# A change to a kernel

A Trainium2 kernel in raw Bass. Each change is traced through the code before it is run; then its result is given, and at the end why.

## The inputs

From the reference program:

~~~python
D_MODEL = 2048
BATCH = 1
SEQ = 256
DEPTH = 1
CHUNK = 64
N_MEM = 256
POOL_WINDOWS = (2, 4, 8, 16)
POOL_GROUPS = len(POOL_WINDOWS)
POOL_WIDTH = D_MODEL
POOL_GROUP_DIM = POOL_WIDTH // POOL_GROUPS
SSD_EXPAND = 2
SSD_INNER = SSD_EXPAND * D_MODEL
SSD_HEAD_DIM = 64
SSD_HEADS = SSD_INNER // SSD_HEAD_DIM
SSD_GROUPS = 8
SSD_STATE = 128
SSD_CONV = 4
SSD_CONV_DIM = SSD_INNER + 2 * SSD_GROUPS * SSD_STATE
N_BRANCH = 2
IN_COLS = POOL_WIDTH + SSD_INNER + SSD_CONV_DIM + SSD_HEADS + N_BRANCH * D_MODEL
X_HEADS = 4
X_HEAD_DIM = 128
X_WIDTH = X_HEADS * X_HEAD_DIM
D_FF = 5632
EPS = 1e-6
kernel_name = "hybrid_pool_ssd_macaron_sandwich_block"
~~~

The reference program's inputs, by name, type and shape:

~~~text
x: float32 [1, 256, 2048]
mem: float32 [1, 256, 2048]
ffn1_pre_g: float32 [1, 2048]
ffn1_w1: float32 [1, 2048, 5632]
ffn1_w3: float32 [1, 2048, 5632]
ffn1_w2: float32 [1, 5632, 2048]
ffn1_post_g: float32 [1, 2048]
mix_pre_g: float32 [1, 2048]
w_in: float32 [1, 2048, 16448]
b_gate: float32 [1, 4096]
pool_w: float32 [1, 4, 512, 512]
pool_scale: float32 [1, 2048]
w_pool_out: float32 [1, 2048, 2048]
conv_w: float32 [1, 4, 6144]
conv_b: float32 [1, 6144]
dt_bias: float32 [1, 64]
a_log: float32 [1, 64]
d_skip: float32 [1, 64]
ssd_norm_g: float32 [1, 4096]
w_ssd_out: float32 [1, 4096, 2048]
w_mix_out: float32 [1, 2048, 2048]
mix_post_g: float32 [1, 2048]
xattn_pre_g: float32 [1, 2048]
mem_norm_g: float32 [1, 2048]
w_q: float32 [1, 2048, 512]
w_k: float32 [1, 2048, 512]
w_v: float32 [1, 2048, 512]
w_xo: float32 [1, 512, 2048]
xattn_post_g: float32 [1, 2048]
ffn2_pre_g: float32 [1, 2048]
ffn2_w1: float32 [1, 2048, 5632]
ffn2_w3: float32 [1, 2048, 5632]
ffn2_w2: float32 [1, 5632, 2048]
ffn2_post_g: float32 [1, 2048]
~~~

## The kernel

This version passes the check below. Parts that the changes do not touch are left out, as marked.

~~~python
from contextlib import ExitStack
import concourse.bass as bass
from concourse import mybir
ALU = mybir.AluOpType
ACT = mybir.ActivationFunctionType
F32 = mybir.dt.float32
F32R = mybir.dt.float32r
BF16 = mybir.dt.bfloat16
AX = mybir.AxisListType
P = 128
RING = 4
AHEAD = 3
CK = 2
NCOL = 512
# ... lines 15 to 21 left out
def hybrid_block(nc, x, mem, ffn1_pre_g, ffn1_w1, ffn1_w3, ffn1_w2, ffn1_post_g, mix_pre_g, w_in, b_gate,
# ... lines 23 to 26 left out
    _, S, D = x.shape
    DFF = ffn1_w1.shape[2]
    INNER = w_ssd_out.shape[1]
    CONV = conv_w.shape[2]
    HEADS = dt_bias.shape[1]
    GROUPS = (CONV - INNER) // 2 // P
    HPG = HEADS // GROUPS
    T = S // P
    KD = D // P
    M = NCOL // P
    NJ = D // NCOL
    NP = DFF // NCOL
    CD = KD // CK
    CF = DFF // P // CK
    CI = INNER // P // CK
# ... lines 42 to 83 left out
    def first(name):
        return jobs[name][1]
# ... lines 86 to 92 left out
    def row_count(name):
        return 1 + [n for n in row_users if slot(n) == slot(name)].index(name)
    areas = {0: [], 1: []}
    for q in range(4):
        areas[q % 2].append(("pre0", q))
    areas[0] += [("hidden", 0, NP - 1)]
    for q in range(4):
        areas[q % 2].append(("pre1", q))
# ... lines 101 to 108 stand in the diff
    areas[1] += ["score1", "probT1"]
    for q in range(4):
        areas[q % 2].append(("pre3", q))
    areas[0] += [("hidden", 1, NP - 1)]
    def use(k, name):
        return areas[k].index(name) + 1
    split_kinds = ("pre0", "pre1", "pre2", "pre3", "hidden", "merged", "mem")
    splits = {k: [n for n in areas[k] if isinstance(n, tuple) and n[0] in split_kinds] for k in (0, 1)}
    def high_use(k, name):
        return sum(1 if n[0] in ("hidden", "merged") else 2 for n in splits[k][:splits[k].index(name) + 1])
    with ExitStack() as ctx:
        def at(name, kb, shape, dt=F32):
            return nc.alloc_sbuf_tensor_at(name, shape, dt, offset=BASE + int(kb * KB))
# ... lines 122 to 124 left out
        res = at("res", 48, [P, T, D])
        uh = at("uh", 64, [P, KD, S], F32R)
        ul = at("ul", 80, [P, KD, S], F32R)
        hidh = at("hidh", 96, [P, DFF // P, S], F32R)
# ... lines 129 to 135 stand in the diff
        mixl = at("mixl", 112, [P, KD, S], F32R)
        poolh = at("poolh", 128, [P, M, S], F32R)
        pooll = at("pooll", 132, [P, M, S], F32R)
# ... lines 139 to 145 left out
        yn = at("yn", 96, [P, INNER // P, S])
# ... lines 147 to 152 left out
        csb = at("csb", 152, [P, HPG, T, P])
        xc = at("xc", 160, [P, M, S])
        X = at("X", 164, [P, T, NCOL])
# ... lines 156 to 161 stand in the diff
        dtw = at("dtw", 184, [P, 8, HEADS])
        DTR, AB, EX, LG = 0, 2, 4, 6
        cst = at("cst", 168, [P, P])
# ... lines 165 to 169 left out
        ynh = at("ynh", 128, [P, INNER // P, S], F32R)
        ynl = at("ynl", 96, [P, INNER // P, S], F32R)
        sig_b = at("sig_b", 160, [P, T, D])
        memh = at("memh", 96, [P, KD, S], F32R)
# ... lines 174 to 179 stand in the diff
        prob = at("prob", 156, [P, T, X_HEADS, S])
        probT = at("probT", 164, [P, T, X_HEADS, S])
        oh = at("oh", 172, [P, M, S], F32R)
# ... lines 183 to 188 left out
        cols = at("cols", 205.5, [P, 368])
# ... lines 190 to 198 left out
        G_COL = {"pre0": 0, "pre1": KD, "pre2": 2 * KD, "pre3": 3 * KD, "mem": 4 * KD}
        PS_COL, NG_COL, CW_COL, CB_COL = 5 * KD, 6 * KD, 8 * KD, 8 * KD + 192
        J = ctx.enter_context(nc.psum_tensor("J", [P, 2, T, NCOL], F32))
        A = ctx.enter_context(nc.psum_tensor("A", [P, 2, T, NCOL], F32))
# ... lines 203 to 206 left out
        def area(k):
            return A[:, k].rearrange("p t (a n) -> p (t a) n", n=S)
        cs_dram = nc.dram_tensor("cs_dram", [T, HEADS, P], F32).ap()
        def sem(name):
            return ctx.enter_context(nc.semaphore(name))
# ... lines 212 to 218 left out
        t_ready = [sem("t_ready0"), sem("t_ready1")]
        t_high = [sem("t_high0"), sem("t_high1")]
        t_moved = [sem("t_moved0"), sem("t_moved1")]
# ... lines 222 to 230 left out
        turned_ready = sem("turned_ready")
        hid_loaded = sem("hid_loaded")
# ... lines 233 to 257 left out
        gated = sem("gated")
        y_squares = sem("y_squares")
# ... lines 260 to 266 stand in the diff
        max_ready = sem("max_ready")
        probs = sem("probs")
# ... lines 269 to 273 left out
        o_high = sem("o_high")
        o_low = sem("o_low")
# ... lines 276 to 288 stand in the diff
            return before + name[-1]
        HALVES = {("down", 0, NJ - 1): 3, "v": 1, ("xo", NJ - 1): CX, ("down", 1, NJ - 1): 3}
        def half(name):
            return list(HALVES).index(name) + 1
        def panel(w, k, col):
            return w[k * CK * P:(k + 1) * CK * P, col].rearrange("(k p) n -> p k n", p=P)
        C1 = D + INNER
# ... lines 296 to 299 left out
        def _(sp):
            sp.dma_start(ident[:], identity).then_inc(ident_loaded, 16)
            chunk = [0]
            def load(src, i=None, per=0, view=None, top=False):
                c = chunk[0]
                r = c % RING
                if i is not None or c >= RING:
                    sp.wait_ge(low, lin(c - RING + 1, i, per))
                if top and i is not None:
                    sp.sem_inc(panels, 1)
                dst = raw[:, r] if view is None else view(r)
                sp.dma_start(dst, src).then_inc(loaded[r], 16)
# ... lines 312 to 378 left out
            for n in range(2 * T):
                t, c = n // 2, slice(n % 2 * D // 2, (n % 2 + 1) * D // 2)
# ... lines 381 to 384 left out
        def _(pool):
            def load_row(name, src, i=None):
# ... lines 387 to 399 stand in the diff
                        load_row(("down", f, o), g[0:1, bass.ds(i * (2 * NCOL) + o * NCOL, NCOL)], i)
            for n, g in enumerate((mix_pre_g, xattn_pre_g, ffn2_pre_g, mem_norm_g, pool_scale)):
                pool.dma_start(rows[(n + 1) * KD:(n + 2) * KD, 0, :], g[0].rearrange("(b p) -> b p", p=P)).then_inc(rows_loaded, 16)
            pool.dma_start(rows[6 * KD:8 * KD, 0, :], ssd_norm_g[0].rearrange("(b p) -> b p", p=P)).then_inc(rows_loaded, 16)
# ... lines 404 to 415 left out
            pool.wait_ge(t_moved[1], use(1, "csT"))
# ... lines 417 to 419 left out
            def load_csb(g):
                for t in range(T):
                    pool.dma_start(csb[:, :, t, :], cs_dram[t:t + 1, bass.ds(g * HPG, HPG), :].to_broadcast([P, HPG, P])).then_inc(csb_loaded, 16)
# ... lines 423 to 436 stand in the diff
            move_turned(1)
            down_rows(1, ffn2_post_g)
        @block.tensor
        def _(pe):
            chunk = [0]
            def take(i=None, per=0):
                c = chunk[0]
                pe.wait_ge(high, lin(c + 1, i, per))
                pe.wait_ge(low, lin(c + 1, i, per))
                chunk[0] += 1
                return c % RING
            def claim(name, i=None, per=1):
                n = number(name)
                if n >= 2:
                    pe.wait_ge(evacuated[n % 2], lin(n // 2, i, per))
            def token_chunks(name, xh, xl, ks, last_k, i=None, per=0, before=None):
                o = tok(slot(name))
                for k in ks:
                    if before is not None:
                        before(k)
                    r = take(i, per)
                    for kk in range(CK):
                        for t in range(T):
                            a, b = xh[:, k * CK + kk, t * P:(t + 1) * P], xl[:, k * CK + kk, t * P:(t + 1) * P]
                            nc.tensor.matmul(o[:, t], b, wh[:, r, kk], start=(k == 0 and kk == 0), stop=False)
                            nc.tensor.matmul(o[:, t], a, wh[:, r, kk], start=False, stop=False)
                            mm = nc.tensor.matmul(o[:, t], a, wl[:, r, kk], start=False,
                                                  stop=(k == last_k and kk == CK - 1))
                    mm.then_inc(used, 1)
# ... lines 466 to 495 left out
            def claim_area(k, name, i=None, per=1):
                n = use(k, name) - 1
                if n >= 1:
                    pe.wait_ge(t_moved[k], lin(n, i, per))
            def turn(k, src):
                o = area(k)
                for m in range(M):
                    for t in range(T):
                        tr = nc.tensor.transpose(o[:, m, t * P:(t + 1) * P], src[:, t, m * P:(m + 1) * P], ident[:])
                tr.then_inc(t_ready[k], 1)
# ... lines 506 to 513 left out
            def turn_halves(n, qs):
                for t in range(T):
                    for q in qs:
# ... lines 517 to 519 left out
                        for m in range(M):
                            c = slice(q * NCOL + m * P, q * NCOL + (m + 1) * P)
                            tr = nc.tensor.transpose(area(q % 2)[:, m, t * P:(t + 1) * P], res[:, t, c], ident[:])
# ... lines 523 to 530 left out
            def turn_rows():
                pe.wait_ge(rows_loaded, 16 * 9)
                widths = (P, 96, 96, 48)
                for n, wd in enumerate(widths):
                    tr = nc.tensor.transpose(J[:, 1, 0, sum(widths[:n]):sum(widths[:n + 1])], rows[0:wd, n, :], ident[0:wd, 0:wd])
                tr.then_inc(cols_ready, 1)
            def ffn(f):
                def turn_hidden():
                    pe.wait_ge(evacuated[slot(("up", f, 0))], moved(("up", f, NP - 1)))
                    claim_area(0, ("hidden", f, NP - 1))
                    turn(0, hid)
# ... lines 542 to 585 left out
            feature_chunks("pin0", uh, ul, range(0, 2), CD - 1, before=pre_wait(1))
            turn_halves(1, (2, 3))
            feature_chunks("pin0", uh, ul, range(2, 7), CD - 1, before=pre_wait(1))
            pe.wait_ge(normed, 2)
            claim_area(0, "rbc")
            nc.tensor.matmul(A[:, 0, 0, 0:S], ones[:], diag[:].rearrange("p t n -> p (t n)"), start=True, stop=True).then_inc(t_ready[0], 1)
            feature_chunks("pin0", uh, ul, range(7, CD), CD - 1, before=pre_wait(1))
# ... lines 593 to 609 left out
            for t in range(T):
                tr = nc.tensor.transpose(A[:, 1, 0, t * HEADS:(t + 1) * HEADS], dt_rows[:, t * P:(t + 1) * P], ident[0:HEADS, 0:HEADS])
            tr.then_inc(t_ready[1], 1)
# ... lines 613 to 618 left out
            nc.tensor.matmul(A[:, 1, 1, 0:HEADS], upper[:], small[:, AV], start=True, stop=True).then_inc(t_ready[1], 1)
            feature_chunks("pin1", uh, ul, range(7, CD), CD - 1)
            claim_area(1, "csT")
            nc.tensor.transpose(A[:, 1, 0, 0:P], small[:, CS:CS + T].rearrange("p t h -> p (t h)"), ident[:]).then_inc(t_ready[1], 1)
# ... lines 623 to 636 left out
            def cb(half, pair):
# ... lines 638 to 643 left out
                mm.then_inc(t_ready[1], 1)
            claim("B1")
            feature_chunks("B1", uh, ul, range(0, 5), CD - 1)
            cb(0, 0)
            feature_chunks("B1", uh, ul, range(5, 6), CD - 1)
# ... lines 649 to 658 stand in the diff
                claim(("x", 0), i)
                if i is None:
                    feature_chunks(("x", 0), uh, ul, range(0, 5), CD - 1, i, per)
                    cb(1, 0)
                    feature_chunks(("x", 0), uh, ul, range(5, 6), CD - 1, i, per)
# ... lines 664 to 675 stand in the diff
                tr.then_inc(t_ready[0], 1)
                token_chunks(("z", 0), uh, ul, range(5, CD), CD - 1, i, per)
                pe.wait_ge(w_ready, lin(1, i, 1))
                pe.wait_ge(xdt_ready, lin(1, i, 1))
                claim_area(1, ("Y", 0), i)
# ... lines 681 to 685 left out
                mm.then_inc(t_ready[1], 1)
            group()
            with pe.Fori(1, GROUPS) as g:
                group(g)
# ... lines 690 to 699 stand in the diff
                claim_area(0, ("merged", j))
# ... lines 701 to 726 stand in the diff
            feature_chunks("k", memh, meml, range(7, CD), CD - 1)
            claim("q")
            feature_chunks("q", uh, ul, range(0, 2), CD - 1, before=pre_wait(2))
            turn_res(2, (2, 3))
            feature_chunks("q", uh, ul, range(2, CD), CD - 1, before=pre_wait(2))
            claim("v")
            token_chunks("v", memh, meml, range(0, 1), CD - 1)
            pe.wait_ge(evacuated[slot("k")], moved("k"))
            pe.wait_ge(evacuated[slot("q")], moved("q"))
            for t in range(T):
# ... lines 737 to 739 left out
                mm.then_inc(t_ready[t], 1)
            token_chunks("v", memh, meml, range(1, 7), CD - 1)
            pe.wait_ge(probs_scaled, T)
            for mt in range(T):
                claim_area(mt, f"probT{mt}")
                for h in range(X_HEADS):
                    for t in range(T):
                        tr = nc.tensor.transpose(area(mt)[:, h, t * P:(t + 1) * P], prob[:, t, h, mt * P:(mt + 1) * P], ident[:])
                tr.then_inc(t_ready[mt], 1)
            last_by_half("v", memh, meml, CD)
            claim("attend")
            for mt in range(T):
                pe.wait_ge(t_moved[mt], use(mt, f"probT{mt}"))
# ... lines 753 to 772 left out
        def _(act):
            at_chunk = [0]
            act.dma_start(rows[0:KD, 0, :], ffn1_pre_g[0].rearrange("(b p) -> b p", p=P)).then_inc(first_row_loaded, 16)
            def advance(i=None, per=0):
                c = at_chunk[0] + AHEAD
                at_chunk[0] += 1
                if c < NCH:
                    r = c % RING
                    act.wait_ge(loaded[r], lin(16 * (c // RING + 1), i, 16 * per // RING))
                    if i is not None or c >= RING:
                        act.wait_ge(used, lin(c - RING + 1, i, per))
                    nc.scalar.activation(wh[:, r], raw[:, r], ACT.Copy).then_inc(high, 1)
            def to(n, i=None, per=0):
                assert at_chunk[0] <= n, (at_chunk[0], n)
                while at_chunk[0] < n:
                    advance(i, per)
            def done(i=None, per=0):
                act.wait_ge(used, lin(at_chunk[0], i, per))
            def first_split(r):
                act.wait_ge(loaded[r], 16)
                nc.scalar.activation(wh[:, r], raw[:, r], ACT.Copy).then_inc(high, 1)
# ... lines 794 to 822 left out
            def split_area(k, name, gain, dst):
                act.wait_ge(t_ready[k], use(k, name))
                for m in range(M):
                    a = nc.scalar.activation(dst[:, m], area(k)[:, m], ACT.Copy, scale=cols[:, gain + m:gain + m + 1])
                    if m % 2 == 1:
                        a.then_inc(t_high[k], 1)
# ... lines 829 to 905 left out
            act.wait_ge(t_moved[1], use(1, "dt"))
            nc.scalar.activation(dtw[:, EX:EX + T], dtw[:, DTR:DTR + T], ACT.Abs).then_inc(dt_func, 1)
            act.wait_ge(dt_func, 2)
            nc.scalar.activation(dtw[:, EX:EX + T], dtw[:, EX:EX + T], ACT.Exp, scale=-1.0).then_inc(dt_func, 1)
# ... lines 910 to 912 left out
            def pool_high(g):
# ... lines 914 to 916 left out
                nc.scalar.activation(poolh[:], win_a[:], ACT.Copy).then_inc(pooled_high, 1)
# ... lines 918 to 935 left out
            def conv_silu(name, dst, n, i=None, per=0):
                act.wait_ge(conv_done, lin(CONVS.index(name) + 1, i, 1))
                nc.scalar.activation(dst, dst, ACT.Silu).then_inc(n, 1)
# ... lines 939 to 954 left out
            def finish_square(g0, i=None):
                act.wait_ge(gated, lin(g0 + 1, i, 1))
                for t in range(T):
                    sq = nc.scalar.activation(zs[:, t], yb[:, t], ACT.Square, accum_out=ssq_res[:, t:t + 1])
                sq.then_inc(y_squares, 1)
            def finish_z(g0, i=None):
# ... lines 961 to 979 stand in the diff
                at_chunk[0] = c0
                per = 2 * CD
                if i is not None:
                    finish_z(0, i - 1)
                to(c0 + 2, i, per)
                if i is not None:
                    finish_square(0, i - 1)
                to(c0 + 3, i, per)
                if i is not None:
                    root(g_root + 1, i - 1)
# ... lines 990 to 1005 stand in the diff
                to(c0 + 2 * CD, i, per)
            group()
            with act.Fori(1, GROUPS) as g:
                group(g)
            c0 = first(("gate_b", 0))
            at_chunk[0] = c0
            finish_z(GROUPS - 1)
            to(c0 + 2)
            finish_square(GROUPS - 1)
# ... lines 1015 to 1025 stand in the diff
                nc.scalar.activation(sig_b[:, :, j * NCOL:(j + 1) * NCOL], sig_b[:, :, j * NCOL:(j + 1) * NCOL],
                                     ACT.Sigmoid).then_inc(gate_ready, 1)
                if j < NJ - 1:
                    for b in range(3 * j, min(3 * j + 3, GROUPS)):
                        to(end(("gate_b", j)) + 2 + b - 3 * j)
# ... lines 1031 to 1039 stand in the diff
                if t >= 1:
                    act.wait_ge(mem_squares, t)
                nc.scalar.activation(mem_junk[:], memx[:, t], ACT.Square, accum_out=ssq_res[:, t:t + 1]).then_inc(mem_squares, 1)
                to(at_chunk[0] + 1)
            next_root()
            for j in range(NJ):
# ... lines 1046 to 1055 stand in the diff
            pre_high(2, 1)
            to(end("k"))
            done()
            nc.scalar.activation(kT[:], feat(slot("k")), ACT.Copy).then_inc(evacuated[slot("k")], 1)
# ... lines 1060 to 1068 left out
            nc.scalar.activation(qT[:], feat(slot("q")), ACT.Copy).then_inc(evacuated[slot("q")], 1)
# ... lines 1070 to 1079 left out
            for mt in range(T):
                act.wait_ge(t_ready[mt], use(mt, f"probT{mt}"))
                nc.scalar.activation(probT[:, mt], area(mt), ACT.Copy).then_inc(t_moved[mt], 1)
            to(end("v"))
            act.wait_ge(half_done, half("v"))
            nc.scalar.activation(V[:, 0], tok(slot("v"))[:, 0], ACT.Copy).then_inc(v_moved, 1)
            done()
            nc.scalar.activation(V[:, 1], tok(slot("v"))[:, 1], ACT.Copy).then_inc(v_moved, 1)
            act.wait_ge(v_moved, T)
            act.sem_inc(evacuated[slot("v")], 1)
            for b in range(2):
                act.wait_ge(attended, b + 1)
                nc.scalar.activation(oh[:, 2 * b:2 * b + 2], feat(slot("attend"))[:, 2 * b:2 * b + 2], ACT.Copy).then_inc(o_high, 1)
# ... lines 1093 to 1105 left out
        def _(dve):
# ... lines 1107 to 1109 left out
            def link(ins):
                steps[0] += 1
                ins.then_inc(step, 1)
                dve.wait_ge(step, lin(steps[0], *loop))
            def advance(i=None, per=0):
                c = at_chunk[0] + AHEAD
                at_chunk[0] += 1
                if c < NCH:
                    r = c % RING
                    dve.wait_ge(high, lin(c + 1, i, per))
                    nc.vector.tensor_tensor(wl[:, r], raw[:, r], wh[:, r].bitcast(F32), ALU.subtract).then_inc(low, 1)
            def to(n, i=None, per=0):
                assert at_chunk[0] <= n, (at_chunk[0], n)
                while at_chunk[0] < n:
                    advance(i, per)
            def done(i=None, per=0):
# ... lines 1126 to 1165 left out
            def post_halves(n, name, factor, between=lambda q: None):
# ... lines 1167 to 1169 left out
                for t in range(T):
                    ap = slice(t, t + 1)
                    dve.wait_ge(half_squares, T * HALF_NORMS.index(n) + t + 1)
                    link(nc.vector.tensor_reduce(ssum[:, ap], ssq_job[:, t], AX.X, ALU.add))
                    nc.vector.tensor_scalar(sv[:, ap], ssum[:, ap], f / D, f * EPS, ALU.mult, ALU.add).then_inc(var_ready, 1)
# ... lines 1175 to 1195 left out
            def low_area(k, name, gain, hi, dst):
                for m in range(M):
                    if m % 2 == 0:
                        dve.wait_ge(t_high[k], high_use(k, name) - 1 + m // 2)
                    l = nc.vector.scalar_tensor_tensor(out=dst[:, m], in0=area(k)[:, m], scalar=cols[:, gain + m:gain + m + 1],
                                                       in1=hi[:, m].bitcast(F32), op0=ALU.mult, op1=ALU.subtract)
                l.then_inc(t_moved[k], 1)
            def pre_low(n, q):
                low_area(q % 2, (f"pre{n}", q), G_COL[f"pre{n}"] + q * M, uh[:, q * M:(q + 1) * M], ul[:, q * M:(q + 1) * M])
            def pre_root(n):
                dve.wait_ge(res_squares, squares_before(n) + T)
                roots[0] += 1
                nc.vector.tensor_scalar(sv, ssq_res, 1.0 / D, EPS, ALU.mult, ALU.add).then_inc(var_ready, 1)
                dve.wait_ge(root_ready, roots[0])
            def pre_norm_behind(n, first_splits=lambda r: None):
# ... lines 1211 to 1219 left out
                if n == 0:
                    dve.wait_ge(cols_ready, 3)
                    nc.vector.tensor_copy(cols[:, KD:], J[:, 1, 0, KD:368]).then_inc(cols_ready, 1)
                advance()
                pre_root(n)
                if n != 1:
                    nc.vector.reciprocal(sr_u, ss).then_inc(normed, 1)
                else:
                    link(nc.vector.reciprocal(sr_u, ss))
# ... lines 1229 to 1242 stand in the diff
                        h, l = (in_blocks(x[:, bass.ds(i * M, M), t * P:(t + 1) * P]) for x in (hidh, hidl))
                        o = nc.vector.tensor_tensor(l, hraw_blocks(t), h.bitcast(F32), ALU.subtract)
                    o.then_inc(hid_low, 1)
                def last_low():
                    dve.wait_ge(t_high[0], high_use(0, ("hidden", f, NP - 1)))
                    sl = slice((NP - 1) * M, NP * M)
                    nc.vector.tensor_tensor(hidl[:, sl], area(0), hidh[:, sl].bitcast(F32), ALU.subtract).then_inc(t_moved[0], 1)
                def pair(i=None):
# ... lines 1251 to 1253 left out
                    if i is not None:
                        hidden_low(i - 1)
                    to(c0 + 2 * CD, i, 2 * CD)
                    done(i, 2 * CD)
                    dve.wait_ge(evacuated[slot(g)], lin(moved(g), i, 1))
                    for t in range(T):
                        h = nc.vector.scalar_tensor_tensor(out=hid[:, t], in0=tok(slot(u))[:, t], scalar=sr_u[:, t:t + 1],
# ... lines 1261 to 1270 stand in the diff
                to(d0 + 2)
                last_low()
# ... lines 1273 to 1276 left out
            nc.vector.tensor_copy(cols[:, 0:KD], J[:, 0, 0, 0:KD]).then_inc(cols_ready, 1)
# ... lines 1278 to 1282 left out
            def pool_window(g):
                done()
                nc.vector.tensor_tensor(pool_x[:], feat(slot(f"pin{g}")), rbc[:].unsqueeze(1).to_broadcast([P, M, S]),
                                        ALU.mult).then_inc(evacuated[slot(f"pin{g}")], 1)
# ... lines 1287 to 1290 left out
                src = pool_x
                for n in range(g + 1):
                    dst = (win_a, win_b)[n % 2]
# ... lines 1294 to 1296 left out
                    src = dst
# ... lines 1298 to 1300 left out
                nc.vector.tensor_tensor(win_a[:], win_b[:], pool_x[:], ALU.subtract).then_inc(pooled_ready, 1)
            def pool_low(g):
                dve.wait_ge(pooled_high, g + 1)
                nc.vector.tensor_tensor(pooll[:], win_a[:], poolh[:].bitcast(F32), ALU.subtract).then_inc(pooled_low, 1)
# ... lines 1305 to 1313 left out
            def conv_in(name, i=None, per=0):
                done(i, per)
                o = bc_in if i is None and isinstance(name, str) else x_in
                nc.vector.tensor_tensor(o[:], feat(slot(name)), rbc[:].unsqueeze(1).to_broadcast([P, M, S]),
                                        ALU.mult).then_inc(evacuated[slot(name)], 1)
                dve.wait_ge(evacuated[slot(name)], lin(moved(name), i, 1))
# ... lines 1320 to 1398 left out
            with dve.Fori(0, NJ) as j:
# ... lines 1400 to 1410 left out
                dve.sem_inc(evacuated[slot(("gate_a", 0))], 1)
# ... lines 1412 to 1414 left out
                nc.vector.tensor_tensor(F[:, :, bass.ds(j * NCOL, NCOL)], tok(slot(("pool_out", 0))), sig_a[:],
                                        ALU.mult).then_inc(merged, 1)
                dve.wait_ge(merged, j + 1)
                dve.sem_inc(evacuated[slot(("pool_out", 0))], 1)
# ... lines 1419 to 1423 left out
            def cb_masked(half, pair):
                dve.wait_ge(t_ready[1], use(1, ("cb", 2 * half + pair)))
# ... lines 1426 to 1430 left out
                l.then_inc(t_moved[1], 1)
# ... lines 1432 to 1440 left out
            def finish_gate(g0, i=None):
                dve.wait_ge(t_ready[1], lin(use(1, ("Y", g0)), i, 1))
                nc.vector.tensor_tensor(yb[:], A[:, 1], yb[:], ALU.add).then_inc(t_moved[1], 1)
                dve.wait_ge(t_moved[1], lin(use(1, ("Y", g0)), i, 1))
                dve.wait_ge(evacuated[slot(("z", 0))], lin(moved(("z", g0)), i, 1))
                nc.vector.tensor_tensor(yb[:], yb[:], zs[:], ALU.mult).then_inc(gated, 1)
            def finish_var(g0, i=None):
                dve.wait_ge(y_squares, lin(g0 + 1, i, 1))
                nc.vector.tensor_scalar(sv, ssq_res, 1.0 / WG, EPS, ALU.mult, ALU.add).then_inc(var_ready, 1)
            def finish_scale(g0, i=None):
                dve.wait_ge(root_ready, lin(g_root + g0 + 1, i, 1))
                link(nc.vector.reciprocal(sr, ss))
# ... lines 1453 to 1458 stand in the diff
            step0 = steps[0]
            def group(i=None):
# ... lines 1461 to 1463 left out
                steps[0] = step0 if i is None else step0 + FIRST_STEPS
                loop[0], loop[1] = i, GROUP_STEPS
                if i is None:
                    dve.wait_ge(used, c0)
                    dve.wait_ge(t_moved[1], use(1, ("cb", 1)))
# ... lines 1469 to 1483 left out
                if i is None:
                    dve.wait_ge(t_moved[1], use(1, ("cb", 3)))
                dve.wait_ge(csb_loaded, lin(16 * T, i, 16 * T))
                for h in range(HPG):
# ... lines 1488 to 1492 left out
                    if i is None and h == HPG // 2 - 1:
# ... lines 1494 to 1497 left out
                to(c0 + CD + 4, i, per)
                dve.wait_ge(exp_ready, lin(1, i, 1))
# ... lines 1500 to 1506 stand in the diff
                link(nc.vector.tensor_tensor(heads(yb[:]), heads(X[:]),
                                             d_bc[:, dt_sl].unsqueeze(1).unsqueeze(3).to_broadcast([P, T, HPG, HEAD_DIM]), ALU.mult))
# ... lines 1509 to 1511 left out
            with dve.Fori(1, GROUPS) as g:
# ... lines 1513 to 1517 left out
            c0 = first(("gate_b", 0))
            at_chunk[0] = c0
            to(c0 + 1)
            finish_gate(GROUPS - 1)
            to(c0 + 3)
            finish_var(GROUPS - 1)
            to(c0 + 4)
# ... lines 1525 to 1532 stand in the diff
                done()
                row_wait(name)
                for t in range(T):
                    b = nc.vector.scalar_tensor_tensor(out=sig_b[:, t, j * NCOL:(j + 1) * NCOL], in0=tok(slot(name))[:, t],
                                                       scalar=sr_u[:, t:t + 1], in1=row_bc[:, slot(name)], op0=ALU.mult, op1=ALU.add)
                b.then_inc(gate_biased, 1)
                dve.wait_ge(gate_biased, NJ + j + 1)
                dve.sem_inc(evacuated[slot(name)], 1)
                if j < NJ - 1:
# ... lines 1542 to 1547 stand in the diff
                                        ALU.subtract).then_inc(t_moved[0], 1)
# ... lines 1549 to 1556 stand in the diff
                sg = sig_b[:, :, j * NCOL:(j + 1) * NCOL]
                Fj = F[:, :, j * NCOL:(j + 1) * NCOL]
# ... lines 1559 to 1564 stand in the diff
            dve.wait_ge(mem_squares, T)
# ... lines 1566 to 1577 stand in the diff
            pre_low(2, 1)
            to(end("k") + 2)
            pre_low(2, 2)
# ... lines 1581 to 1584 left out
            nc.vector.tensor_scalar(sr_q, sr_u, float(P) ** -0.5, None, ALU.mult).then_inc(normed, 1)
            to(first("v") + 1)
            dve.wait_ge(normed, 3)
            for t in range(T):
                n = slice(t * X_HEADS, (t + 1) * X_HEADS)
                dve.wait_ge(t_ready[t], use(t, f"score{t}"))
                link(nc.vector.tensor_reduce(smax[:, 0, n], area(t), AX.X, ALU.max))
                nc.vector.tensor_scalar(smax[:, 1, n], smax[:, 0, n], sr_q[:, t:t + 1], -1.0, ALU.mult, ALU.mult).then_inc(max_ready, 1)
            for t in range(T):
# ... lines 1594 to 1597 left out
                dve.sem_inc(t_moved[t], 1)
                link(nc.vector.reciprocal(smax[:, 3, n], smax[:, 2, n]))
                nc.vector.tensor_tensor(prob[:, t], prob[:, t], smax[:, 3, n].unsqueeze(2).to_broadcast([P, X_HEADS, S]),
                                        ALU.mult).then_inc(probs_scaled, 1)
# ... lines 1602 to 1642 left out
~~~

## The check

Each version is built for the chip and then run in the instruction-level simulator with its race detector on. The run must end, and the outputs must be finite and agree with the reference within bounds. A version can fail by a data race, a semaphore race, a deadlock, NaN or inf, wrong values, a read of memory that it has not written, or a refusal by the build. The simulator fills memory that was never written with NaN and refuses most reads of bytes that still belong to an earlier tile. The race detector takes semaphore waits and drains, with what follows from them, as order. Queue order serves between TensorE's matmuls and transposes, except in the row-tile case below; on another engine it does not order a compute instruction's write after an earlier compute instruction's read, whatever the distance. It also counts as data races, when nothing orders them, two engines on one PSUM bank and 32-partition quadrant, reads included; two matmuls from different row tiles of one tiling mode into one bank and quadrant; and two Pool instructions in which different Q7 cores both read or both write the same 16 partitions, the cores being counted from each operand's start partition. A wait on an engine's compute instruction covers its earlier compute instructions. Most reads of SBUF or PSUM bytes last written under another tensor's name are refused, padding included.

## Change 1, to the kernel above

~~~diff
--- before.py
+++ after.py
@@ -101,8 +101,8 @@
     areas[0] += ["rbc"]
     areas[1] += ["dt", "cs", "csT", ("cb", 0), ("cb", 1), ("cb", 2), ("cb", 3)] + [("Y", g) for g in range(GROUPS)]
     for g in range(GROUPS):
-        areas[0] += [("xT", g), ("yT", g)]
-    areas[0] += [("merged", j) for j in range(NJ)] + [("mem", q) for q in range(4)]
+        areas[0] += [("xT", g)]
+    areas[0] += [("merged", NJ - 1)]
     for q in range(4):
         areas[q % 2].append(("pre2", q))
     areas[0] += ["score0", "probT0"]
@@ -129,7 +129,7 @@
         hidl = at("hidl", 140, [P, DFF // P, S], F32R)
         silu_g = at("silu_g", 184, [P, T, NCOL])
         hid = at("hid", 188, [P, T, NCOL])
-        turned = at("turned", 192, [P, NCOL // 32, T, 32])
+        turned = at("turned", 192, [P, M, M, T, 32])
         hraw = at("hraw", 196, [P, M, S])
         F = at("F", 184, [P, T, D])
         mixh = at("mixh", 96, [P, KD, S], F32R)
@@ -156,6 +156,9 @@
         Xdt = at("Xdt", 168, [P, T, NCOL])
         zs = at("zs", 172, [P, T, NCOL])
         yb = at("yb", 176, [P, T, NCOL])
+        y_turn = at("y_turn", 172, [P, M, M, T, 32])
+        m_turn = at("m_turn", 176, [P, M, M, T, 32])
+        m_raw = at("m_raw", 180, [P, M, S])
         rbc = at("rbc", 180, [P, S])
         small = at("small", 181, [P, 8, HEADS])
         DTV, AV, CS, REM, EA = 0, 2, 4, 6, 7
@@ -174,6 +177,8 @@
         meml = at("meml", 112, [P, KD, S], F32R)
         memx = at("memx", 128, [P, T, D])
         mem_junk = at("mem_junk", 176, [P, D], BF16)
+        mem_turn = at("mem_turn", 144, [P, 4, M, M, T, 32])
+        mem_raw = at("mem_raw", 160, [P, KD, S])
         kT = at("kT", 144, [P, M, S])
         V = at("V", 148, [P, T, NCOL])
         qT = at("qT", 152, [P, M, S])
@@ -260,7 +265,18 @@
         y_normed = sem("y_normed")
         yn_high = sem("yn_high")
         yn_low = sem("yn_low")
+        y_turned = sem("y_turned")
+        y_loaded = sem("y_loaded")
+        y_free = sem("y_free")
         merged = sem("merged")
+        m_turned = sem("m_turned")
+        m_loaded = sem("m_loaded")
+        m_high = sem("m_high")
+        m_low = sem("m_low")
+        mem_turned = sem("mem_turned")
+        mem_moved = sem("mem_moved")
+        mem_high = sem("mem_high")
+        mem_low = sem("mem_low")
         mem_loaded = sem("mem_loaded")
         mem_squares = sem("mem_squares")
         mem_normed = sem("mem_normed")
@@ -276,13 +292,16 @@
         stored = sem("stored")
         def lin(static, i, per):
             return static if i is None else i * per + static
+        MEM_MARKS = {0: ((1, 6, 0),), 1: ((2, 2, 1), (2, 5, 2)), 2: ((3, 1, 3),)}
         CONVS = ["B0", "C0", "B1", "C1", ("x", 0)]
         def turned_before(f):
             return f * (NP - 1)
         def in_blocks(x):
             return x.rearrange("p k (a n) -> p k a n", n=32)
+        def by_block(x, t):
+            return x.rearrange("p k (a t n) -> p k t a n", t=T, n=32)[:, :, t]
         def hraw_blocks(t):
-            return hraw[:].rearrange("p k (a t n) -> p k t a n", t=T, n=32)[:, :, t]
+            return by_block(hraw[:], t)
         def squares_of(name):
             stage = ("down", 0) if name[:2] == ("down", 0) else ("down", 1) if name[:2] == ("down", 1) else name[0]
             before = {("down", 0): 0, "mix_out": NJ - 1, "xo": 2 * NJ - 1, ("down", 1): 3 * NJ - 2}[stage]
@@ -387,13 +406,25 @@
                 s = slot(name)
                 pool.wait_ge(evacuated[s], lin(number(name) // 2, i, 1))
                 pool.dma_start(row_bc[:, s], src.to_broadcast([P, NCOL])).then_inc(row_loaded[s], 16)
+            def move_block(dst, src, done):
+                for c in range(M):
+                    for a in range(P // 32):
+                        pool.dma_start(dst[32 * c:32 * (c + 1), :, a * 64:(a + 1) * 64],
+                                       src[32 * a:32 * (a + 1), c].rearrange("p k t n -> p k (t n)")).then_inc(done, 16)
+            def move_natural(dst, src, done):
+                for c in range(M):
+                    for a in range(P // 32):
+                        pool.dma_start(dst[32 * c:32 * (c + 1)].rearrange("p k (t a n) -> p (k t) a n", t=T, n=32)[:, :, a],
+                                       src[32 * a:32 * (a + 1), c].rearrange("p k t n -> p (k t) n")).then_inc(done, 16)
+            def move_y(g):
+                pool.wait_ge(y_turned, g + 1)
+                move_natural(yn[:, g * M:(g + 1) * M], y_turn, y_loaded)
+                pool.wait_ge(y_loaded, 256 * (g + 1))
+                pool.sem_inc(y_free, 1)
             def move_turned(f):
                 for j in range(NP - 1):
                     pool.wait_ge(turned_ready, turned_before(f) + j + 1)
-                    for c in range(M):
-                        for a in range(P // 32):
-                            pool.dma_start(hraw[32 * c:32 * (c + 1), :, a * 64:(a + 1) * 64],
-                                           turned[32 * a:32 * (a + 1), c::4].rearrange("p b t n -> p b (t n)")).then_inc(hid_loaded, 16)
+                    move_block(hraw, turned, hid_loaded)
             def down_rows(f, g):
                 with pool.Fori(0, NJ // 2) as i:
                     for o in range(2):
@@ -423,14 +454,27 @@
             load_csb(0)
             with pool.Fori(0, NJ) as j:
                 load_row(("gate_a", 0), b_gate[0:1, bass.ds(j * NCOL, NCOL)], j)
-            with pool.Fori(1, GROUPS) as g:
+            pool.sem_inc(y_free, 1)
+            for g in range(1, GROUPS):
                 pool.wait_ge(seg_ready, g)
                 load_csb(g)
-            for j in range(NJ):
+                move_y(g - 1)
+            for j in range(2):
                 load_row(("gate_b", j), b_gate[0:1, D + j * NCOL:D + (j + 1) * NCOL])
+            move_y(GROUPS - 1)
+            for j in range(2, NJ):
+                load_row(("gate_b", j), b_gate[0:1, D + j * NCOL:D + (j + 1) * NCOL])
+            for j in range(NJ - 1):
+                pool.wait_ge(m_turned, j + 1)
+                move_block(m_raw, m_turn, m_loaded)
             pool.wait_ge(used, end(("ssd_out", NJ - 1)))
             pool.dma_start(memx[:], mem[0].rearrange("(t p) d -> p t d", p=P)).then_inc(mem_loaded, 16)
-            for j in range(NJ):
+            for j in range(2):
+                load_row(("mix_out", j), mix_post_g[0:1, j * NCOL:(j + 1) * NCOL])
+            for q in range(4):
+                pool.wait_ge(mem_turned, q + 1)
+                move_natural(mem_raw[:, q * M:(q + 1) * M], mem_turn[:, q], mem_moved)
+            for j in range(2, NJ):
                 load_row(("mix_out", j), mix_post_g[0:1, j * NCOL:(j + 1) * NCOL])
             for j in range(NJ):
                 load_row(("xo", j), xattn_post_g[0:1, j * NCOL:(j + 1) * NCOL])
@@ -649,10 +693,6 @@
             cb(0, 1)
             feature_chunks("B1", uh, ul, range(6, CD), CD - 1)
             feature_job("C1")
-            def turn_y(g0, i=None):
-                pe.wait_ge(y_normed, lin(g0 + 1, i, 1))
-                claim_area(0, ("yT", g0), i, 2)
-                turn(0, yb)
             def group(i=None):
                 chunk[0] = first(("x", 0))
                 per = 2 * CD
@@ -664,12 +704,11 @@
                     cb(1, 1)
                 else:
                     feature_chunks(("x", 0), uh, ul, range(0, 6), CD - 1, i, per)
-                    turn_y(0, i - 1)
                 feature_chunks(("x", 0), uh, ul, range(6, CD), CD - 1, i, per)
                 claim(("z", 0), i)
                 token_chunks(("z", 0), uh, ul, range(0, 5), CD - 1, i, per)
                 pe.wait_ge(xc_silu, lin(1, i, 1))
-                claim_area(0, ("xT", 0), i, 2)
+                claim_area(0, ("xT", 0), i, 1)
                 for t in range(T):
                     for m in range(M):
                         tr = nc.tensor.transpose(A[:, 0, t, m * P:(m + 1) * P], xc[:, m, t * P:(t + 1) * P], ident[:])
@@ -690,10 +729,7 @@
             chunk[0] = first(("gate_b", 0))
             for j in range(NJ):
                 claim(("gate_b", j))
-                token_chunks(("gate_b", j), uh, ul, range(0, 6), CD - 1)
-                if j == 0:
-                    turn_y(GROUPS - 1)
-                token_chunks(("gate_b", j), uh, ul, range(6, CD), CD - 1)
+                token_chunks(("gate_b", j), uh, ul, range(CD), CD - 1)
             pe.wait_ge(yn_low, GROUPS)
             def turn_merged(j):
                 pe.wait_ge(merged, NJ + j + 1)
@@ -701,26 +737,18 @@
                 turn(0, F[:, :, j * NCOL:(j + 1) * NCOL])
             for j in range(NJ):
                 claim(("ssd_out", j))
-                token_chunks(("ssd_out", j), ynh, ynl, range(0, 3), CI - 1)
-                if j >= 1:
-                    turn_merged(j - 1)
-                token_chunks(("ssd_out", j), ynh, ynl, range(3, CI), CI - 1)
+                token_chunks(("ssd_out", j), ynh, ynl, range(CI), CI - 1)
             for j in range(NJ):
                 claim(("mix_out", j))
                 if j == 0:
-                    pe.wait_ge(t_moved[0], use(0, ("merged", NJ - 2)))
+                    pe.wait_ge(m_low, NJ - 1)
                 for k in range(CD):
                     if j == 0 and k == 3:
                         turn_merged(NJ - 1)
                     if j == 0 and k == CD - 2:
                         pe.wait_ge(t_moved[0], use(0, ("merged", NJ - 1)))
-                    if (j, k) in ((1, 3), (1, 6), (2, 1), (2, 4)):
-                        q = ((1, 3), (1, 6), (2, 1), (2, 4)).index((j, k))
-                        pe.wait_ge(mem_normed, T)
-                        claim_area(0, ("mem", q))
-                        turn(0, memx[:, :, q * NCOL:(q + 1) * NCOL])
                     token_chunks(("mix_out", j), uh, ul, range(k, k + 1), CD - 1)
-            pe.wait_ge(t_moved[0], use(0, ("mem", 3)))
+            pe.wait_ge(mem_low, 4)
             claim("k")
             feature_chunks("k", memh, meml, range(0, 7), CD - 1)
             turn_res(2, (0, 1))
@@ -961,19 +989,10 @@
                 act.wait_ge(used, lin(end(("z", g0)), i, 2 * CD))
                 if i is not None or g0 >= 1:
                     act.wait_ge(root_ready, lin(g_root + g0, i, 1))
+                    act.wait_ge(y_free, lin(1 + g0, i, 1))
                 for t in range(T):
                     a = nc.scalar.activation(zs[:, t], tok(slot(("z", 0)))[:, t], ACT.Silu, scale=sr_u[:, t:t + 1])
                 a.then_inc(evacuated[slot(("z", 0))], 1)
-            def finish_y(g0, i=None):
-                act.wait_ge(t_ready[0], lin(use(0, ("yT", g0)), i, 2))
-                for m in range(M):
-                    if i is None:
-                        dst, sc = yn[:, g0 * M + m], cols[:, NG_COL + g0 * M + m:NG_COL + g0 * M + m + 1]
-                    else:
-                        dst = yn[:, bass.ds(i * M + (g0 * M + m), 1)].rearrange("p a n -> p (a n)")
-                        sc = cols[:, bass.ds(i * M + (NG_COL + g0 * M + m), 1)]
-                    a = nc.scalar.activation(dst, area(0)[:, m], ACT.Copy, scale=sc)
-                a.then_inc(t_moved[0], 1)
             g_root = roots[0]
             def group(i=None):
                 c0 = first(("x", 0))
@@ -990,16 +1009,13 @@
                 else:
                     to(c0 + 4)
                     conv_silu("C1", cT[:], bc_silu)
-                to(c0 + 7, i, per)
-                if i is not None:
-                    finish_y(0, i - 1)
                 to(c0 + CD, i, per)
                 act.wait_ge(seg_ready, lin(1, i, 1))
                 nc.scalar.activation(E[:], E[:], ACT.Exp).then_inc(exp_ready, 1)
                 to(c0 + CD + 4, i, per)
                 conv_silu(("x", 0), xc[:], xc_silu, i)
                 to(c0 + CD + 6, i, per)
-                act.wait_ge(t_ready[0], lin(use(0, ("xT", 0)), i, 2))
+                act.wait_ge(t_ready[0], lin(use(0, ("xT", 0)), i, 1))
                 if i is not None:
                     act.wait_ge(gated, i)
                 nc.scalar.activation(X[:], A[:, 0], ACT.Copy).then_inc(t_moved[0], 1)
@@ -1015,11 +1031,11 @@
             to(c0 + 3)
             roots[0] = g_root + GROUPS
             root(roots[0])
-            to(c0 + 7)
-            finish_y(GROUPS - 1)
             def yn_split(b):
-                act.wait_ge(t_moved[0], use(0, ("yT", GROUPS - 1)))
-                nc.scalar.activation(ynh[:, b * M:(b + 1) * M], yn[:, b * M:(b + 1) * M], ACT.Copy).then_inc(yn_high, 1)
+                act.wait_ge(y_loaded, 256 * GROUPS)
+                for k in range(b * M, (b + 1) * M):
+                    a = nc.scalar.activation(ynh[:, k], yn[:, k], ACT.Copy, scale=cols[:, NG_COL + k:NG_COL + k + 1])
+                a.then_inc(yn_high, 1)
             for j in range(NJ):
                 to(end(("gate_b", j)) + 1)
                 act.wait_ge(gate_biased, NJ + j + 1)
@@ -1031,9 +1047,16 @@
                         yn_split(b)
             for j in range(NJ):
                 nxt = first(("ssd_out", j + 1)) if j < NJ - 1 else first(("mix_out", 0))
-                to(nxt + 3)
-                act.wait_ge(t_ready[0], use(0, ("merged", j)))
-                nc.scalar.activation(uh[:, j * M:(j + 1) * M], area(0), ACT.Copy).then_inc(t_high[0], 1)
+                if j < NJ - 1:
+                    to(nxt + 8)
+                    act.wait_ge(m_loaded, 256 * (j + 1))
+                    for t in range(T):
+                        a = nc.scalar.activation(in_blocks(uh[:, j * M:(j + 1) * M, t * P:(t + 1) * P]), by_block(m_raw[:], t), ACT.Copy)
+                    a.then_inc(m_high, 1)
+                else:
+                    to(nxt + 3)
+                    act.wait_ge(t_ready[0], use(0, ("merged", j)))
+                    nc.scalar.activation(uh[:, j * M:(j + 1) * M], area(0), ACT.Copy).then_inc(t_high[0], 1)
             to(first(("mix_out", 0)) + 4)
             act.wait_ge(mem_loaded, 16)
             for t in range(T):
@@ -1046,10 +1069,13 @@
                 to(end(("mix_out", j)))
                 done()
                 job_square(("mix_out", j), squares_of(("mix_out", j)), col=slice(j, j + 1))
-                marks = {0: ((1, 3, 0), (1, 6, 1)), 1: ((2, 1, 2), (2, 4, 3))}.get(j, ())
-                for jj, k, q in marks:
+                for jj, k, q in MEM_MARKS.get(j, ()):
                     to(first(("mix_out", jj)) + k)
-                    split_area(0, ("mem", q), G_COL["mem"] + q * M, memh[:, q * M:(q + 1) * M])
+                    act.wait_ge(mem_moved, 256 * (q + 1))
+                    for m in range(q * M, (q + 1) * M):
+                        c = G_COL["mem"] + m
+                        a = nc.scalar.activation(memh[:, m], mem_raw[:, m], ACT.Copy, scale=cols[:, c:c + 1])
+                    a.then_inc(mem_high, 1)
             next_root()
             to(first("k") + 7)
             pre_high(2, 0)
@@ -1229,14 +1255,16 @@
                     for t in range(T):
                         d = nc.vector.tensor_scalar(diag[:, t], ident[:], sr_u[:, t:t + 1], None, ALU.mult)
                     d.then_inc(normed, 1)
+            def turn_blocks(dst, src, done):
+                for t in range(T):
+                    tr = nc.vector.transpose(dst.rearrange("p c k t n -> p t k c n")[:, t], src[:, t].rearrange("p (k c n) -> p k c n", k=M, n=32))
+                tr.then_inc(done, 1)
             def ffn(f):
                 c0 = first(("gate", f, 0))
                 g, u = ("gate", f, 0), ("up", f, 0)
-                def turn_blocks(i=None):
+                def turn_hidden(i=None):
                     dve.wait_ge(evacuated[slot(u)], lin(moved(u), i, 1))
-                    for t in range(T):
-                        tr = nc.vector.transpose(turned[:, :, t], hid[:, t].rearrange("p (b n) -> p b n", n=32))
-                    tr.then_inc(turned_ready, 1)
+                    turn_blocks(turned, hid, turned_ready)
                 def hidden_low(i):
                     dve.wait_ge(hid_high, lin(turned_before(f) + 1, i, 1))
                     for t in range(T):
@@ -1261,10 +1289,10 @@
                                                            in1=silu_g[:, t], op0=ALU.mult, op1=ALU.mult)
                     h.then_inc(evacuated[slot(u)], 1)
                 pair()
-                turn_blocks()
+                turn_hidden()
                 with dve.Fori(1, NP - 1) as j:
                     pair(j)
-                    turn_blocks(j)
+                    turn_hidden(j)
                 pair(NP - 1)
                 d0 = first(("down", f, 0))
                 at_chunk[0] = d0
@@ -1453,6 +1481,8 @@
                 for t in range(T):
                     l = nc.vector.tensor_scalar(yb[:, t], yb[:, t], sr[:, t:t + 1], None, ALU.mult)
                 l.then_inc(y_normed, 1)
+                dve.wait_ge(y_normed, lin(g0 + 1, i, 1))
+                turn_blocks(y_turn, yb, y_turned)
             g_root = roots[0]
             GROUP_STEPS = 5
             FIRST_STEPS = 2
@@ -1500,7 +1530,7 @@
                 c = cbm[:, 0:1] if i is None else cbm[:, bass.ds(i, 1)]
                 nc.vector.tensor_tensor(E[:], E[:], c.to_broadcast([P, HPG, 3 * P]), ALU.mult).then_inc(w_ready, 1)
                 to(c0 + CD + 6, i, per)
-                dve.wait_ge(t_moved[0], lin(use(0, ("xT", 0)), i, 2))
+                dve.wait_ge(t_moved[0], lin(use(0, ("xT", 0)), i, 1))
                 dt_sl = slice(0, HPG) if i is None else bass.ds(i * HPG, HPG)
                 nc.vector.tensor_tensor(heads(Xdt[:]), heads(X[:]), small[:, DTV:DTV + T, dt_sl].unsqueeze(3).to_broadcast([P, T, HPG, HEAD_DIM]),
                                         ALU.mult).then_inc(xdt_ready, 1)
@@ -1525,8 +1555,10 @@
             finish_scale(GROUPS - 1)
             def yn_split(b):
                 dve.wait_ge(yn_high, b + 1)
-                nc.vector.tensor_tensor(ynl[:, b * M:(b + 1) * M], yn[:, b * M:(b + 1) * M],
-                                        ynh[:, b * M:(b + 1) * M].bitcast(F32), ALU.subtract).then_inc(yn_low, 1)
+                for k in range(b * M, (b + 1) * M):
+                    l = nc.vector.scalar_tensor_tensor(out=ynl[:, k], in0=yn[:, k], scalar=cols[:, NG_COL + k:NG_COL + k + 1],
+                                                       in1=ynh[:, k].bitcast(F32), op0=ALU.mult, op1=ALU.subtract)
+                l.then_inc(yn_low, 1)
             for j in range(NJ):
                 name = ("gate_b", j)
                 to(end(name))
@@ -1542,6 +1574,12 @@
                     for b in range(3 * j, min(3 * j + 3, GROUPS)):
                         to(end(name) + 2 + b - 3 * j)
                         yn_split(b)
+            def merged_moved_low(j):
+                dve.wait_ge(m_high, j + 1)
+                for t in range(T):
+                    h, l = (in_blocks(x[:, j * M:(j + 1) * M, t * P:(t + 1) * P]) for x in (uh, ul))
+                    o = nc.vector.tensor_tensor(l, by_block(m_raw[:], t), h.bitcast(F32), ALU.subtract)
+                o.then_inc(m_low, 1)
             def merged_low(j):
                 dve.wait_ge(t_high[0], high_use(0, ("merged", j)))
                 nc.vector.tensor_tensor(ul[:, j * M:(j + 1) * M], area(0), uh[:, j * M:(j + 1) * M].bitcast(F32),
@@ -1549,8 +1587,8 @@
             for j in range(NJ):
                 name = ("ssd_out", j)
                 if j >= 1:
-                    to(first(name) + 3)
-                    merged_low(j - 1)
+                    to(first(name) + 8)
+                    merged_moved_low(j - 1)
                 to(end(name))
                 done()
                 dve.wait_ge(gate_ready, NJ + j + 1)
@@ -1559,6 +1597,9 @@
                 nc.vector.tensor_tensor(sg, tok(slot(name)), sg, ALU.mult).then_inc(evacuated[slot(name)], 1)
                 dve.wait_ge(evacuated[slot(name)], moved(name))
                 nc.vector.tensor_tensor(Fj, Fj, sg, ALU.add).then_inc(merged, 1)
+                if j < NJ - 1:
+                    dve.wait_ge(merged, NJ + j + 1)
+                    turn_blocks(m_turn, Fj, m_turned)
             to(first(("mix_out", 0)) + 3)
             merged_low(NJ - 1)
             to(first(("mix_out", 0)) + 6)
@@ -1566,12 +1607,22 @@
             inv_root(ssq_res, D)
             for t in range(T):
                 nc.vector.tensor_scalar(memx[:, t], memx[:, t], sr[:, t:t + 1], None, ALU.mult).then_inc(mem_normed, 1)
+            dve.wait_ge(mem_normed, T)
+            for q in range(4):
+                turn_blocks(mem_turn[:, q], memx[:, :, q * NCOL:(q + 1) * NCOL], mem_turned)
+                if q % 2 == 1:
+                    advance()
             for j in range(NJ):
                 to(end(("mix_out", j)))
                 gained(("mix_out", j), squares_of(("mix_out", j)) + 1, col=slice(j * NCOL, (j + 1) * NCOL), last=1.0 if j == NJ - 1 else None)
-                for jj, k, q in {0: ((1, 3, 0), (1, 6, 1)), 1: ((2, 1, 2), (2, 4, 3))}.get(j, ()):
+                for jj, k, q in MEM_MARKS.get(j, ()):
                     to(first(("mix_out", jj)) + k)
-                    low_area(0, ("mem", q), G_COL["mem"] + q * M, memh[:, q * M:(q + 1) * M], meml[:, q * M:(q + 1) * M])
+                    dve.wait_ge(mem_high, q + 1)
+                    for m in range(q * M, (q + 1) * M):
+                        c = G_COL["mem"] + m
+                        l = nc.vector.scalar_tensor_tensor(out=meml[:, m], in0=mem_raw[:, m], scalar=cols[:, c:c + 1],
+                                                           in1=memh[:, m].bitcast(F32), op0=ALU.mult, op1=ALU.subtract)
+                    l.then_inc(mem_low, 1)
             post_norm(2, ("mix_out", NJ - 1), pause=advance)
             to(first("k") + 7)
             pre_low(2, 0)
~~~

### Trace

**1. Hunks in order.**
- `areas[0]` loses the yT, early merged and mem entries.
- `turned` becomes `[P, M, M, T, 32]`.
- New SBUF: `y_turn` 172, `m_turn` 176, `m_raw` 180, `mem_turn` 144, `mem_raw` 160.
- Eleven semaphores; `MEM_MARKS`; `by_block`.
- Pool: `move_block`, `move_natural`, `move_y`, a static group loop, reordered row loads.
- PE: `turn_y`, early `turn_merged` and mem turns removed; waits become `m_low` and `mem_low`.
- ACT: `finish_y` removed, `y_free` wait added, splits read `yn`, `m_raw`, `mem_raw`.
- DVE: shared `turn_blocks`, and new low parts.

**2. Area counts.** With GROUPS = 8, area 0 has one xT per group. `claim_area(0, ("xT", 0), i, 1)` waits for one more per trip. ACT increments `t_moved[0]` once per group in the X copy and PE increments `t_ready[0]` once, so stride 1 is right in all three waits. Merged appears once: `t_ready[0]`, `t_high[0]` and `t_moved[0]` each get one increment at j = 3. `high_use` counts merged as 1, and no mem entry is left, so pre2 counts follow.

**3. Is the block permutation right?** DVE transposes 32x32 blocks: src partition 32a+i, column 128k+32c+j goes to partition 32a+j, element i of `[c, k, t]`. Both source and destination are walked as (k, c, n), 4x4x32. `move_block` puts `[32a+j, c, k, t, i]` at partition 32c+j, chunk k, offset 64a+32t+i. That is layout (a t n), which `by_block` undoes against `in_blocks` of `uh`. FFN's old `c::4` picked block 4k+c, the same set. `move_natural` writes (k t), a, n: offset 256k+128t+32a+i. Merging k and t is legal, since 256 = 2·128 in the destination and 64 = 2·32 in the source. The partition stays in dim 0 in all of them, as the Trainium skill's SBUF page requires.

**4. y_turn over zs.** Each is 4 KiB at 172. ACT's Square writes `zs`; DVE waits `y_squares` in `finish_var` before `turn_blocks(y_turn, yb, y_turned)`. The next `zs` writer is `finish_z` for group g, waiting `y_free` >= 1+g. Pool gives 1 at the start, then one per `move_y`. Group 0: value 1, met. Group 1: 2, after `move_y(0)`. Group 7: 8, after `move_y(6)`. Each increment follows `wait_ge(y_loaded, 256*(g+1))`, 16 DMAs of 16, so only full counts are used. DVE's write of `y_turn` for g comes after `evacuated` of z g, hence after that `y_free`.

**5. Same-engine reuse of yb.** `turn_blocks` reads `yb`, and the same group later writes `yb` as X·D. Queue order does not serve on DVE. Before that write DVE waits `exp_ready`, which ACT raises after `seg_ready`, raised by later DVE work on E. The exact place of the `finish_scale` call is left out; its old use fits an early one. The read of scaled `yb` is guarded by the new `wait_ge(y_normed, ...)`.

**6. Could Pool's order deadlock the groups?** At g: wait `seg_ready` g (from group g-1), load csb g, then `y_turned` g, made in group g from group g-1's data. DVE's group g needs csb g, already issued. For z 7 ACT needs only `move_y(6)`. `load_row(("gate_b", 1))` needs z 7's evacuation, which is independent of later Pool work. `move_y(7)` needs `y_turned` 8, reached at gate_b's early chunks. DVE evacuates gate_b 0 before `yn_split` waits. No cycle.

**7. yn, ynh, ynl.** DMA writes `yn` at 96–128, over mixh and mixl. PE's reads of those precede the Y matmul that DVE waited on. ACT waits 2048 on `y_loaded`, then writes `ynh` scaled; DVE forms yn·gain − ynh in place, identical bytes per k, and later k's bytes are untouched. Gain columns are 96 + k, k up to 31. `sig_b` columns for j = 2, t = 1 land on 172–174, over `y_turn`; DVE has by then waited `yn_high` in j = 0, which follows the last DMA.

**8. m_turn and m_raw.** `m_turn` lies on `yb`; its last read feeds `y_turned`, covered by `yn_high`. `m_raw` 180–184 covers `rbc` and `small`; Pool waits `m_turned`, after DVE's `done()` on ssd_out 0 and `gate_ready` from ACT. Other tensors between 180 and 184 may be in left-out lines. Reuse: turn j = 1 comes after `merged_moved_low(0)`, which waited `m_high` 1, itself behind `m_loaded` 256. DMA j = 1 into `m_raw` waits `m_turned` 2, later than both reads. For j = 2 the counts are 3 and 768.

**9. Progress in ssd_out.** CI = 16. DVE stops at first+8 with low parts ready up to +11; ACT stops at the same +8. `m_loaded` needs only Pool and DMA. PE runs ahead on prepared chunks. At mix_out 0, PE waits `m_low` 3, given in ssd_out 3. The last j goes through area 0 at k = 3, with `merged` = 8. `uh` writes follow DVE's `done()`, hence all gate_b reads.

**10. Memory norm.** `memx` is loaded after `used` reaches the end of ssd_out. `mem_turn` 144–160 then replaces `ynh`, with PE done. `mem_raw` 160–176 replaces `sig_b`, whose last DVE read precedes `mem_turned`. `mem_junk` lies on `m_turn`; ACT had waited `m_loaded` 768. The reads wait `mem_normed` T. After `to(+6)` two `advance()` calls give +8 = CD, so `to(end(("mix_out", 0)))` holds with equality. ACT passes +6 and reaches the end without needing the moves.

**11. Marks and rows.** q = 0 at (1,6), then (2,2), (2,5), (3,1), with `mem_moved` 256 to 1024. Both engines use the same list, and each mark exceeds the end of the job before it. Whether `gained` advances chunks itself is left out. Rows mix_out 0 and 1 are loaded before the moves; row 2 needs mix_out 0's evacuation, which does not depend on row 2. PE waits `mem_low` 4 before k. `kT`, `qT`, `prob` and `probT` overwrite these buffers only after ACT's 1024 wait and DVE's low parts.

**12. Operand legality.** `turn_blocks` uses SBUF fp32 operands with three free dims. `dst.rearrange` is called on the tensor itself for `turned`, `y_turn` and `m_turn`, where other code writes `[:]` first; no printed line decides it. The scaled subtract has one `[P,1]` scalar and two SBUF inputs starting at partition 0.

**13. Weighing.** No certain fault was found. The riskiest access is `y_turn` reusing `zs` in the loop, closed by `act.wait_ge(y_free, lin(1 + g0, i, 1))`. Residual risk is the handle's `rearrange` and unseen scratch buffers. The version is expected to pass.

Verdict before the run: it passes the check (chance of passing: 79 in 100).

### Result

The version failed with a semaphore race.

~~~text
SemaphoreRace: Activation (I-13343) waits for semaphore $171 mem_moved >= 256, which can be met by Pool (I-2362) (incremented it to 16), Pool (I-2363) (incremented it to 32), Pool (I-2364) (incremented it to 48), Pool (I-2365) (incremented it to 64), Pool (I-2366) (incremented it to 80), Pool (I-2367) (incremented it to 96), Pool (I-2368) (incremented it to 112), Pool (I-2369) (incremented it to 128), Pool (I-2370) (incremented it to 144), Pool (I-2371) (incremented it to 160), Pool (I-2372) (incremented it to 176), Pool (I-2373) (incremented it to 192), Pool (I-2374) (incremented it to 208), Pool (I-2375) (incremented it to 224), Pool (I-2376) (incremented it to 240), Pool (I-2377) (incremented it to 256) and also by Pool (I-2380) (incremented it to 288), Pool (I-2381) (incremented it to 304), Pool (I-2382) (incremented it to 320), Pool (I-2383) (incremented it to 336), Pool (I-2384) (i
~~~

## Trying a fix

Activation's `mem_moved` >= 256, the q = 0 wait in the `MEM_MARKS` loop, is met by Pool I-2362 to I-2377 (16 to 256), but also with I-2380 and later (288 upward); the message is cut. `move_natural` issues 16 DMAs of 16 per q. Between two q, Pool waits only `mem_turned` >= q+1, and DVE turns all four q without waiting for any move. So q = 1's increments come after neither Activation's wait nor q = 0's completions, and can fill the 256 while q = 0's data is missing. The added loop over q set it off. The repair can order each q's DMAs after the previous 256; a Pool wait does so without tying DVE to Activation. `move_y` already has one; `m_turned` j+2 follows `m_high` j+1, so `m_loaded` is ordered.

~~~diff
--- before.py
+++ after.py
@@ -475,4 +475,5 @@
                 pool.wait_ge(mem_turned, q + 1)
                 move_natural(mem_raw[:, q * M:(q + 1) * M], mem_turn[:, q], mem_moved)
+                pool.wait_ge(mem_moved, 256 * (q + 1))
             for j in range(2, NJ):
                 load_row(("mix_out", j), mix_post_g[0:1, j * NCOL:(j + 1) * NCOL])
~~~

Pool now issues q+1's DMAs only after all 16 of q have landed, so every increment past 256, 512 or 768 follows the increments Activation counts. The waits total 256, 512, 768 and 1024, exactly what is issued. The moves need only DVE's turns, and the later row loads need nothing that waits on them, so no deadlock is expected. The main risk is a data race hidden behind this message, in the reused buffers or left-out lines. Chance of passing: 82 in 100.

The patched version passed the check.

The run confirms that the added Pool wait clears the message and that the check finds no other fault behind it; the patched version was not run on a chip. It is a cure: each quarter's increments now follow the ones counted before. It gives up the overlap between quarters' moves, and its last wait, for 1024, also holds back rows 2 and 3 and the loads after them without need for this fault. The try's sentence that the later row loads need nothing that waits on the moves does not hold for row 3: it waits for the evacuation of `mix_out` 1, which comes after Activation's wait for 256. There is still no deadlock, because Pool issues the moves earlier and they need only DVE's turns. No other printed place needs mending.

## Why change 1 failed

The rule is in the DMA page of the Trainium skill: with two DMAs in flight on one semaphore, the later one's early engine completions can fill the count, so a wait passes before the earlier data has landed. The waits for 256, 512 and 768 were exposed. Before the change, the four quarters of `memx` were turned by PE through area 0, with no DMA per quarter to count. On a chip, ACT could read stale `mem_raw` and write wrong `memh`; this was not run.

The trace in hindsight. Step 11 went wrong. It recorded "with `mem_moved` 256 to 1024" and treated the counts as sound, never asking whether quarter q+1 could be issued before quarter q's total was reached. Step 10 looked at what `mem_turn` and `mem_raw` overwrite, not at the order of the four moves. The printed code offered the comparison: `move_y` has `pool.wait_ge(y_loaded, 256 * (g + 1))` before the next group, and the mem loop had no such line.

Step 4 noted the full count for `y_loaded`, and step 8 traced the chain for `m_raw`; the same question was not put to the third semaphore. Step 13 ranked `y_turn` as the riskiest access, though its move was already serialised. The run settles its doubt about `rearrange` on a bare tensor: the message shows a built program with numbered instructions.

To carry over. When a change sends several batches of DMAs onto one semaphore and a consumer waits for partial totals, check that each batch is issued only after the previous total has been waited for, directly or through a chain; otherwise add that wait or give each batch its own semaphore.
